# A change to a kernel

A Trainium2 kernel in raw Bass. Each change is traced through the code before it is run; then its result is given, and at the end why.

## The inputs

From the reference program:

~~~python
D_MODEL = 1024
BATCH = 1
SEQ = 1024
DEPTH = 1
DEC_BATCH = 8
DEC_SEQ = 4
PAST_LEN = 2048
PAGE_SIZE = 128
HEAD_DIM = 64
MIX_WIDTH = D_MODEL
DIFF_HEADS = MIX_WIDTH // (4 * HEAD_DIM)
DIFF_WIDTH = DIFF_HEADS * 2 * HEAD_DIM
DIL_WIDTH = MIX_WIDTH - DIFF_WIDTH
DIL_HEADS = DIL_WIDTH // HEAD_DIM
DIL_CONFIGS = ((128, 1), (512, 4), (2048, 16))
MAX_WINDOW = max(w for w, _ in DIL_CONFIGS)
PROJ_WIDTH = 3 * DIFF_WIDTH + 3 * DIL_WIDTH
ROPE_THETA = 10000.0
ATTN_SCALE = HEAD_DIM ** -0.5
Q_BLOCK = 128
N_KEYS = 128
N_EXPERTS = N_KEYS * N_KEYS
PEER_HEADS = 8
PEER_QDIM = 256
PEER_TOPK = 16
PEER_BLOCK = 128
NORM_EPS = 1e-6
SUBLN_EPS = 1e-5
NEG_INF = -1e30
kernel_name = "hymba_diffattn_dilated_peer_adaln_step"
_drawn_inputs = setup_inputs
def setup_inputs(seed: int = 0) -> dict:
    key = jax.random.key(seed)
    ks = jax.random.split(key, 24)
    f32 = jnp.float32
    n_pages = PAST_LEN // PAGE_SIZE
    n_used = DEC_BATCH * n_pages
    n_pool = n_used + max(1, n_used // 4)
    win_buf = min(MAX_WINDOW, PAST_LEN)
    def nrm(k, shape, s=1.0):
        return jax.random.normal(k, shape, f32) * s
    page_table = jax.random.permutation(ks[6], n_pool)[:n_used].reshape(DEC_BATCH, n_pages).astype(jnp.int32)
    return {
        "x_prompt": nrm(ks[0], (BATCH, SEQ, D_MODEL)),
        "x_sample": nrm(ks[1], (DEC_BATCH, DEC_SEQ, D_MODEL)),
        "cache_k_diff": nrm(ks[2], (DEPTH, n_pool, PAGE_SIZE, DIFF_HEADS, 2 * HEAD_DIM)),
        "cache_v_diff": nrm(ks[3], (DEPTH, n_pool, PAGE_SIZE, DIFF_HEADS, 2 * HEAD_DIM)),
        "state_k_win": nrm(ks[4], (DEPTH, DEC_BATCH, win_buf, DIL_HEADS, HEAD_DIM)),
        "state_v_win": nrm(ks[5], (DEPTH, DEC_BATCH, win_buf, DIL_HEADS, HEAD_DIM)),
        "page_table": page_table,
        "c_prompt": nrm(ks[7], (BATCH, D_MODEL)),
        "c_sample": nrm(ks[8], (DEC_BATCH, D_MODEL)),
        "ada_w": nrm(ks[9], (DEPTH, D_MODEL, 6 * D_MODEL), D_MODEL ** -0.5),
        "ada_b": nrm(ks[10], (DEPTH, 6 * D_MODEL), 0.01),
        "norm_attn_g": 1.0 + nrm(ks[11], (DEPTH, D_MODEL), 0.01),
        "norm_ffn_g": 1.0 + nrm(ks[12], (DEPTH, D_MODEL), 0.01),
        "w_in": nrm(ks[13], (DEPTH, D_MODEL, PROJ_WIDTH), D_MODEL ** -0.5),
        "w_o": nrm(ks[14], (DEPTH, MIX_WIDTH, D_MODEL), MIX_WIDTH ** -0.5),
        "diff_lambda": nrm(ks[15], (DEPTH, 4, HEAD_DIM), 0.1),
        "diff_subln_g": 1.0 + nrm(ks[16], (DEPTH, 2 * HEAD_DIM), 0.01),
        "peer_wq": nrm(ks[17], (DEPTH, D_MODEL, PEER_HEADS * PEER_QDIM), D_MODEL ** -0.5),
        "peer_keys": nrm(ks[18], (DEPTH, PEER_HEADS, 2, N_KEYS, PEER_QDIM // 2), (PEER_QDIM // 2) ** -0.5),
        "peer_u": nrm(ks[19], (DEPTH, N_EXPERTS, D_MODEL), D_MODEL ** -0.5),
        "peer_v": nrm(ks[20], (DEPTH, N_EXPERTS, D_MODEL), PEER_HEADS ** -0.5),
        "final_norm_g": 1.0 + nrm(ks[21], (D_MODEL,), 0.01),
    }
def setup_inputs(seed=0):
    import zlib
    import numpy as np
    out = dict(_drawn_inputs(seed))
    spreads = {}
    factors = {'ada_b': 3.217,
     'norm_attn_g': 6.442,
     'norm_ffn_g': 23.991,
     'diff_subln_g': 38.915,
     'final_norm_g': 29.862}
    for name, (base, spread) in spreads.items():
        noise = np.random.default_rng([zlib.crc32(name.encode()), seed]).standard_normal(out[name].shape)
        drawn = base * np.exp(spread * noise) if base else spread * noise
        out[name] = __import__('jax').numpy.asarray(drawn.astype(out[name].dtype))
    for name, factor in factors.items():
        out[name] = (out[name] * factor).astype(out[name].dtype)
    return out
~~~

## The kernel

This version passes the check below. Parts that the changes do not touch are left out, as marked.

~~~python
import math
from contextlib import ExitStack
import concourse.bass as bass
import numpy as np
from concourse import mybir
ACT = mybir.ActivationFunctionType
ALU = mybir.AluOpType
AX = mybir.AxisListType
F32 = mybir.dt.float32
F32R = mybir.dt.float32r
U32 = mybir.dt.uint32
I32 = mybir.dt.int32
ds = bass.ds
P = 128
D = 1024
KC = D // P
TP = 1024
NT = TP // P
NSEQ, SQ = 8, 4
TS = NSEQ * SQ
T = TP + TS
# ... lines 22 to 38 left out
ND = 5
DT = ND * P
NBD, WD = 2, DT // 2
GTK = T - DT
GP = NT - ND
STEPS = GP * P + TS
# ... lines 45 to 93 left out
def project(nc, io, keep):
# ... lines 95 to 101 left out
    BLOCKS = NMOD // PHASES
# ... lines 103 to 106 left out
    with ExitStack() as ctx:
# ... lines 108 to 176 left out
        def own_of(n):
            return slice(CUT * n, CUT * (n + 1))
# ... lines 179 to 182 left out
        def part(n):
            return slice(0, P) if tile(n) < NT else slice(P - TS, P)
# ... lines 185 to 190 left out
        with nc.Block() as block:
# ... lines 192 to 331 left out
            def _(pe):
# ... lines 333 to 350 left out
                def unit(n):
# ... lines 352 to 361 left out
                    cols = slice(i * P, (i + 1) * P) if i < NT else slice(T - P, T)
                    for k in range(KC):
# ... lines 364 to 367 left out
                        mm = split_product(nc, pj[:, n % BANKS], hi[:, k, cols], lo[:, k, cols], whi[:, gi % 2, k],
# ... lines 369 to 397 left out
            def _(v):
# ... lines 399 to 411 left out
                def scaled(n, k):
                    own = own_of(n)
                    if KC * n + k >= 2:
                        v.wait_ge(lo_done, KC * n + k - 1)
                    nc.vector.scalar_tensor_tensor(out=work[:, k % 2, own], in0=xT[:, k, own], scalar=keep.gs1[:, k, 0:1],
                                                   in1=rstd[:, own], op0=ALU.mult, op1=ALU.mult).then_inc(h_done, 1)
# ... lines 418 to 483 left out
                for n in range(2):
                    scaled(n, 0)
                    for k in range(KC):
                        if k + 1 < KC:
                            scaled(n, k + 1)
# ... lines 489 to 499 left out
            def _(pool):
                def low_w(m):
# ... lines 502 to 504 left out
                    ks_of = slice(half * HALF, (half + 1) * HALF)
# ... lines 506 to 519 left out
def load_pages(sp, io, keep, b):
    for p in range(PAGES):
        page = sp.value_load(keep.pages[0:1, b * PAGES + p:b * PAGES + p + 1], min_val=0,
                             max_val=io["kv_pages"].shape[0] - 1)
        sp.dma_start(keep.kv0[:, p], io["kv_pages"][ds(page, 1)].rearrange("a p n -> (a p) n")).then_inc(keep.kv0_in, 16)
def prompt_attn(nc, io, keep):
# ... lines 526 to 530 left out
    with ExitStack() as ctx:
# ... lines 532 to 559 left out
        win_out = [nc.alloc_semaphore(f"a_win_out{u}") for u in range(2)]
# ... lines 561 to 576 left out
        with nc.Block() as block:
            @block.sync
            def _(sp):
                sp.dma_start(bias[:], io["t_prompt_bias"]).then_inc(bias_in, 16)
                sp.dma_start(keep.pages[:], io["page_table"].rearrange("b g -> (b g)").unsqueeze(0)).then_inc(pages_in, 16)
                for j in range(CHUNKS):
                    g, c, u = j // CH, j % CH, j % 2
                    cols = slice(c * P, (c + 1) * P)
                    if j >= 2:
                        sp.wait_ge(turned, fill_qk[j - 2, 3] + 1)
                    for t in range(2):
                        sp.dma_start(qk[:, u, t], view[:, :, 3 * g + t, cols]).then_inc(qk_in[u], 16)
                    if j >= 2:
                        sp.wait_ge(mixed, NB * (j - 1))
                    sp.dma_start(vv[:, u], view[:, :, 3 * g + 2, cols]).then_inc(v_in[u], 16)
# ... lines 592 to 594 left out
            def _(pe):
# ... lines 596 to 606 left out
                def scores(t):
# ... lines 608 to 613 left out
                    for c0 in range(0, w, 512):
                        c1 = min(w, c0 + 512)
                        for s in range(2):
                            rows = slice(HD * s, HD * s + HD)
# ... lines 618 to 630 left out
                def mix(t):
# ... lines 632 to 637 left out
                    for k in range(i + 1):
# ... lines 639 to 641 left out
                        else:
                            for s in range(2):
                                rows = slice(HD * s, HD * s + HD)
# ... lines 645 to 736 left out
            def _(pool):
                with pool.Fori(0, WIN_SHARES // 2) as i:
                    for u in range(2):
                        copy_window(pool, io, "v", 2 * i + u).then_inc(win_out[u], 16)
                        pool.wait_ge(win_out[u], 16 * i + 16)
# ... lines 742 to 746 left out
def sample_attn(nc, io, keep):
# ... lines 748 to 753 left out
    with ExitStack() as ctx:
# ... lines 755 to 788 left out
        kv_in = [keep.kv0_in, nc.alloc_semaphore("s_kv1_in")]
# ... lines 790 to 810 left out
        with nc.Block() as block:
# ... lines 812 to 897 left out
            def _(v):
# ... lines 899 to 910 left out
                def unit(b, g):
                    u = 2 * b + g
                    col = slice(u, u + 1)
# ... lines 914 to 947 left out
                for c in range(CH):
# ... lines 949 to 953 left out
                    for s in range(2):
                        rows = slice(HD * s, HD * s + HD)
# ... lines 956 to 959 left out
            def _(act):
                for u in range(UNITS):
                    col = slice(u, u + 1)
# ... lines 963 to 973 left out
def mix_out(nc, io, keep):
    BLOCKS = (slice(DT, T), slice(0, WD), slice(WD, DT))
# ... lines 976 to 978 left out
    OWN = GP * P
    UNITS = NBL * KC
    HEADS = list(range(CH, KC)) + list(range(CH))
    with ExitStack() as ctx:
# ... lines 983 to 992 left out
        hr = sb("o_hr", [P, GP + 1, D])
# ... lines 994 to 1042 left out
        with nc.Block() as block:
            @block.sync
            def _(sp):
# ... lines 1046 to 1062 left out
                for b in range(NBL):
# ... lines 1064 to 1067 left out
                    if b == 1:
                        sp.wait_ge(h_rows, KC)
                        sp.dma_start(io["s_h"][0:GP].rearrange("g p d -> p g d"), hr[:, 0:GP]).then_inc(stored, 16)
                        for n in range(P // TS):
                            sp.dma_start(io["s_h"][GP, n * TS:(n + 1) * TS], hr[0:TS, GP]).then_inc(stored, 16)
                sp.wait_ge(stored, 16 * (2 * NBL + 1 + P // TS))
            @block.scalar
            def _(act):
# ... lines 1076 to 1101 left out
                def rows_away(k):
                    act.wait_ge(h_turned, k + 1)
                    cols = slice(k * P, (k + 1) * P)
                    pt = pB[:, bank_of(k)].rearrange("p (g n) -> p g n", n=P)
                    nc.scalar.activation(hr[:, 0:GP, cols], pt[:, 0:GP], ACT.Copy)
                    nc.scalar.activation(hr[0:TS, GP, cols], pt[0:TS, GP], ACT.Copy).then_inc(h_rows, 1)
# ... lines 1108 to 1161 left out
            def _(pe):
# ... lines 1163 to 1183 left out
                def turn(k):
# ... lines 1185 to 1190 left out
                    for g in range(GP):
                        nc.tensor.transpose(pt[:, g], hg[:, k % 2, g * P:(g + 1) * P], keep.ident[:])
                    nc.tensor.transpose(pt[0:TS, GP], late[:, k], keep.ident[:]).then_inc(h_turned, 1)
# ... lines 1194 to 1202 left out
                for c in range(CH):
                    for b in range(NBL):
# ... lines 1205 to 1207 left out
                        rows = slice(TS * c, TS * c + TS)
# ... lines 1209 to 1221 left out
            def _(v):
                def add(m):
# ... lines 1224 to 1232 left out
                    cols = slice(BLOCKS[b].start, BLOCKS[b].start + own(b))
                    nc.vector.scalar_tensor_tensor(out=row[:, cols], in0=pj[:, m % BANKS, 0:own(b)], scalar=gate[:, 0:1],
                                                   in1=row[:, cols], op0=ALU.mult, op1=ALU.add).then_inc(added, 1)
                def scaled(b, k):
                    m = KC * b + k
                    if m >= 2:
                        v.wait_ge(lo_done, m - 1)
                    if b == 0 and k >= 2:
                        v.wait_ge(hg_done, k - 1)
                    cols = slice(BLOCKS[b].start, BLOCKS[b].start + own(b))
                    nc.vector.scalar_tensor_tensor(out=part[:, m % 2, 0:own(b)], in0=keep.OT[:, place(k), cols],
                                                   scalar=keep.gs2[:, k, 0:1], in1=rstd[:, 0:own(b)], op0=ALU.mult,
                                                   op1=ALU.mult).then_inc(scaled_done, 1)
                def low(b, k):
                    m = KC * b + k
                    w = own(b)
                    v.wait_ge(scaled_done, m + 1)
                    v.wait_ge(hi_done, m + 1)
                    nc.vector.scalar_tensor_tensor(out=lo_of(b, k)[:, 0:w], in0=part[:, m % 2, 0:w],
                                                   scalar=keep.mod[:, SHIFT2 * KC + k, 0:1], in1=hi_of(b, k)[:, 0:w],
                                                   op0=ALU.add, op1=ALU.subtract).then_inc(lo_done, 1)
                def late_columns():
                    def seqs(ap):
                        return ap.rearrange("p k (b q) -> p k b q", b=NSEQ)
                    def each(vec):
                        return vec.unsqueeze(3).to_broadcast([P, vec.shape[1], NSEQ, SQ])
                    for n in (0, CH):
                        x = nc.vector.tensor_tensor(seqs(late[:, n:n + CH]), seqs(keep.OT[:, place(n):place(n) + CH, TP:T]),
                                                    each(keep.gs2[:, n:n + CH, 1:NCOND]), ALU.mult)
                    step(v, dve, x)
                    step(v, dve, nc.vector.tensor_tensor(late[:], late[:], rstd[:, OWN:GTK].unsqueeze(1)
                                                         .to_broadcast([P, KC, TS]), ALU.mult))
                    nc.vector.tensor_tensor(seqs(late[:]), seqs(late[:]),
                                            each(keep.mod[:, SHIFT2 * KC:(SHIFT2 + 1) * KC, 1:NCOND]), ALU.add
                                            ).then_inc(late_done, 1)
                    v.wait_ge(late_done, 1)
                step(v, dve, nc.vector.tensor_scalar(sub[:], keep.param[:, GSUB:GSUB + 1], (1.0 - LAM_INIT) / TS, None, ALU.mult))
                v.wait_ge(head_summed, CH)
                for b in range(NBL):
                    nc.vector.tensor_scalar(hrs[:, BLOCKS[b]], pB[:, b, 0:width(b)], 1.0 / P, SUBLN_EPS, ALU.mult, ALU.add
                                            ).then_inc(head_mean, 1)
                v.wait_ge(head_root, 1)
                nc.vector.reciprocal(hrs, hrs).then_inc(head_rstd, 1)
                for c in range(CH):
                    for b in range(NBL):
                        q = NBL * c + b
                        v.wait_ge(spread, q + 1)
                        head = keep.OT[:, c, BLOCKS[b]]
                        nc.vector.scalar_tensor_tensor(out=head, in0=head, scalar=sub[:], in1=pB[:, q % BANKS, 0:width(b)],
                                                       op0=ALU.mult, op1=ALU.mult).then_inc(normed, 1)
                for m in range(KC):
                    add(m)
                for b in range(NBL):
                    v.wait_ge(summed, KC * (b + 1))
                    nc.vector.tensor_scalar(rstd[:, 0:width(b)], pB[:, b, 0:width(b)], 1.0 / D, EPS, ALU.mult, ALU.add
                                            ).then_inc(mean_done, 1)
                    v.wait_ge(rooted, b + 1)
# ... lines 1290 to 1299 stand in the diff
                        nc.vector.tensor_tensor(keep.lo_g[:, :, OWN:GTK], late[:], keep.hi_g[:, :, OWN:GTK], ALU.subtract
                                                ).then_inc(late_lo, 1)
def split_product(nc, out, lhs_hi, lhs_lo, rhs_hi, rhs_lo, start, stop):
    nc.tensor.matmul(out, lhs_hi, rhs_hi, start=start, stop=False)
    nc.tensor.matmul(out, lhs_hi, rhs_lo, start=False, stop=False)
    return nc.tensor.matmul(out, lhs_lo, rhs_hi, start=False, stop=stop)
def peer_route(nc, io, keep):
    HALF = P // 2
    GT = 4
    SLOTS = 4
    BEST = 8
    NEAR, FEW = 4, 4
    CAND = NEAR * TOPK + (TOPK - NEAR) * FEW
    NGT = P // GT
    GROUPS = NGT // 2
    ORDER = list(range(ND, NT)) + list(range(ND)) + [NT]
    PLACE = {i: n for n, i in enumerate(ORDER)}
    WIDE = (GTK, DT)
    PER_TILE = WIN_SHARES // (ND - 1)
    COPY_EVERY = -(-NGT // PER_TILE)
    assert PER_TILE * (ND - 1) == WIN_SHARES and -(-NGT // COPY_EVERY) == PER_TILE
    with ExitStack() as ctx:
        def sb(name, shape, dt=F32):
            return ctx.enter_context(nc.sbuf_tensor(name, shape, dt))
        room = keep.OT[:].rearrange("p k t -> p (k t)")
        s, rest = (room[:, n * NHC * NK:(n + 1) * NHC * NK].rearrange("p (c n) -> p c n", n=NK) for n in range(2))
        hot1, hot2 = (room[:, n * NHC * NK:(n + 1) * NHC * NK].rearrange("p (s t n) -> p s t n", s=SLOTS, t=GT)
                      for n in range(2, 4))
        top = room[:, 4 * NHC * NK:4 * NHC * NK + NHC * TOPK].rearrange("p (c k) -> p c k", c=NHC)
        at = sb("r_at", [P, NHC, TOPK], U32)
        atf = at[:].bitcast(F32)
        sums = sb("r_sums", [P, PH, TOPK * TOPK])
        best = sb("r_best", [P, PH, TOPK])
        place = sb("r_place", [P, PH, TOPK], U32)
        part = sb("r_part", [P, 4, PH * TOPK], U32)
        partf = sb("r_partf", [P, 4, PH * TOPK])
        far = sb("r_far", [P, PH * TOPK])
        pick = sb("r_pick", [P, 3, PH * TOPK])
        den = sb("r_den", [P, PH])
        rden = sb("r_rden", [P, PH])
        pickT = sb("r_pickT", [P, 4, P])
        off = sb("r_off", [P, 2, 2, NK])
        second = sb("r_second", [P, SLOTS, GT])
        wh = sb("q_wh", [P, 2, KC, P], F32R)
        wl = sb("q_wl", [P, 2, KC, P], F32R)
        G = sb("r_G", [P, 2, NK, HALF])
        spare = G[:].rearrange("p h i t -> p (h i t)")
        wq = spare[:, 0:2 * D].rearrange("p (u k n) -> p u k n", u=2, k=KC)
        keysT = spare[:, 2 * D:2 * D + NHC * NK].rearrange("p (c n) -> p c n", c=NHC)
        at0 = 2 * D + NHC * NK
        qT = spare[:, at0:at0 + 2 * DT].rearrange("p (u t) -> p u t", u=2)
# ... lines 1351 to 1377 left out
        g_stored = keep.g_stored
        sample_done = nc.alloc_semaphore("r_sample_done")
# ... lines 1380 to 1387 left out
        with nc.Block() as block:
            @block.sync
            def _(sp):
# ... lines 1391 to 1400 left out
                for x in range(2 * NHC):
# ... lines 1402 to 1406 left out
                    if x < NHC:
                        sp.dma_start(io["s_s"][DT:TP, c].rearrange("(i p) n -> p i n", p=P), S[:, x % 2, 0:GP]
                                     ).then_inc(s_stored[x % 2], 16)
                        sp.dma_start(io["s_s"][TP:T, c], S[0:TS, x % 2, GP]).then_inc(s_stored[x % 2], 16)
# ... lines 1411 to 1421 left out
                def store(i):
                    for h in range(2):
                        sp.wait_ge(g_out, NGT * i + GROUPS * (h + 1))
                        sp.dma_start(gview[:, :, i * P + HALF * h:i * P + HALF * (h + 1)], G[:, h]).then_inc(g_stored[h], 16)
                for n in range(GP, len(ORDER)):
                    load(n)
                    if n >= GP + 2:
                        store(n - GP - 2)
                store(ND - 1)
            @block.vector
            def _(v):
                def rows(i, g):
# ... lines 1434 to 1436 left out
                    for t in range(GT - 1):
                        col = slice(GT * g + t, GT * g + t + 1)
# ... lines 1439 to 1441 left out
                def search(i, between):
# ... lines 1443 to 1464 left out
                    for a, b, lo, hi in ((slice(0, NEAR), TOPK, 0, NEAR * TOPK), (slice(NEAR, TOPK), FEW, NEAR * TOPK, CAND)):
# ... lines 1466 to 1525 left out
                def gather_list(i):
                    w, t = width(i), i - ND
                    wgt, scale = total(i)
                    idx = keep.g_idx[:, t * P:(t + 1) * P] if w == P else keep.s_idx[:]
# ... lines 1530 to 1533 left out
                    else:
                        x.then_inc(sample_done, 1)
# ... lines 1536 to 1539 left out
                    else:
                        x.then_inc(sample_done, 1)
# ... lines 1542 to 1568 left out
            def _(act):
                def scores_away(x):
# ... lines 1571 to 1577 left out
                    else:
                        nc.scalar.activation(S[:, u, 0:GP], pS[:, u, 0:GP], ACT.Copy)
                        nc.scalar.activation(S[0:TS, u, GP], pS[0:TS, u, GP], ACT.Copy).then_inc(s_out, 1)
# ... lines 1581 to 1583 left out
                        act.wait_ge(scored, x - 1)
                    if x >= NHC:
                        nc.scalar.activation(qT[:, x % 2].rearrange("p (b w) -> p b w", b=NBD), pq[:, x % 2, :, 0:WD],
                                             ACT.Copy).then_inc(q_out, 1)
                    else:
                        nc.scalar.activation(qT[:, x % 2, 0:GTK], pq[:, x % 2, 0, 0:GTK], ACT.Copy).then_inc(q_out, 1)
                def exps(i):
                    w, n = width(i), PLACE[i]
                    act.wait_ge(shifted, n + 1)
                    nc.scalar.activation(pick[0:w, 2], pick[0:w, 2], ACT.Exp).then_inc(exp_done, 1)
                for x in range(2 * NHC):
                    queries_away(x)
                    if x:
                        scores_away(x - 1)
                    if x in (NHC + 6, NHC + 11):
                        exps(ND if x == NHC + 6 else ND + 1)
                scores_away(2 * NHC - 1)
                exps(ND + 2)
                def make(i, g):
                    u = g % SLOTS
                    col = slice(GT * g + GT - 1, GT * g + GT)
                    for n in range(2):
                        x = nc.scalar.activation(off[:, n, g % 2], keep.iota[:], ACT.Abs, scale=-1.0, bias=pickT[:, n, col])
                    x.then_inc(off_done, 1)
                    act.wait_ge(off_done, NGT * i + g + 1)
                    if NGT * i + g >= SLOTS:
                        act.wait_ge(spread, NGT * i + g - SLOTS + 1)
                    nc.scalar.activation(hot1[:, u, GT - 1], off[:, 0, g % 2], ACT.Relu, scale=pickT[:, 3, col],
                                         bias=pickT[:, 2, col])
                    nc.scalar.activation(hot2[:, u, GT - 1], off[:, 1, g % 2], ACT.Relu, scale=-1.0,
                                         bias=keep.ones[:, 0:1]).then_inc(last_done, 1)
                def leave(i, g):
                    h, at = g // GROUPS, GT * (g % GROUPS)
                    act.wait_ge(spread, NGT * i + g + 1)
                    if i:
                        act.wait_ge(g_stored[h], 16 * i)
                    nc.scalar.activation(G[:, h, :, at:at + GT], pG[:, g % SLOTS].rearrange("p t i -> p i t"),
                                         ACT.Copy).then_inc(g_out, 1)
                for i in range(ND):
                    exps(i)
                    act.wait_ge(pick_out, i + 1)
                    for g in range(SLOTS):
                        make(i, g)
                    for g in range(NGT):
                        leave(i, g)
                        if g + SLOTS < NGT:
                            make(i, g + SLOTS)
                        if i < ND - 1 and g % COPY_EVERY == 0:
                            copy_window(act, io, "k", PER_TILE * i + g // COPY_EVERY).then_inc(keep.win_out, 16)
                        if i == ND - 1 and g == NGT - SLOTS:
                            exps(NT)
# ... lines 1635 to 1641 stand in the diff
                for x in range(2 * NHC):
                    u = x % 2
                    pool.wait_ge(wq_in[u], 16 * (x // 2) + 16)
                    if x >= 2:
                        pool.wait_ge(queried, x - 1)
                    nc.gpsimd.tensor_copy(wh[:, u], wq[:, u]).then_inc(hi_done, 1)
                    pool.wait_ge(hi_done, x + 1)
                    nc.gpsimd.tensor_tensor(wl[:, u], wq[:, u], wh[:, u], ALU.subtract).then_inc(lo_done, 1)
                for i in range(ND):
                    pool.wait_ge(pick_out, i + 1)
                    for q in range(NGT // SLOTS):
                        g0 = SLOTS * q
                        done = NGT * i + g0
                        if done:
                            pool.wait_ge(hot2_done, done)
                        nc.gpsimd.tensor_copy(second[:].rearrange("p s t -> p (s t)"),
                                              pickT[:, 1, GT * g0:GT * (g0 + SLOTS)]).then_inc(second_done, 1)
                        pool.wait_ge(second_done, NGT // SLOTS * i + q + 1)
                        for u in range(SLOTS):
                            if done + u >= SLOTS:
                                pool.wait_ge(spread, done + u - SLOTS + 1)
                            for t in range(GT - 1):
# ... lines 1664 to 1669 stand in the diff
                    u = x % 2
                    pe.wait_ge(lo_done, x + 1)
                    if x >= 2:
                        pe.wait_ge(q_out, x - 1)
                    if x < NHC:
                        for k in range(KC):
                            mm = split_product(nc, pq[:, u, 0, 0:GTK], wh[:, u, k], wl[:, u, k], keep.hi_g[:, k],
                                               keep.lo_g[:, k], k == 0, k == KC - 1)
                    else:
                        for b in range(NBD):
                            cols = slice(b * WD, (b + 1) * WD)
                            for k in range(KC):
                                mm = split_product(nc, pq[:, u, b, 0:WD], wh[:, u, k], wl[:, u, k], keep.hi_d[:, k, cols],
                                                   keep.lo_d[:, k, cols], k == 0, k == KC - 1)
                    mm.then_inc(queried, 1)
                def scores(x):
                    u, c = x % 2, x % NHC
                    pe.wait_ge(q_out, x + 1)
                    if x >= NHC:
                        pe.wait_ge(s_out, x)
                    elif x >= 2:
                        pe.wait_ge(s_out, x - 1)
                    for i in range(ND if x >= NHC else GP + 1):
                        w = P if x >= NHC or i < GP else TS
                        mm = nc.tensor.matmul(pS[0:w, u if i < 4 else 2, i % 4], qT[:, u, i * P:i * P + w], keysT[:, c],
                                              start=True, stop=True)
                    mm.then_inc(scored, 1)
                pe.wait_ge(keys_in, 16)
                for x in range(2 * NHC):
                    queries(x)
                    if x:
                        scores(x - 1)
                scores(2 * NHC - 1)
                for i in range(ND):
                    pe.wait_ge(picked, i + 1)
                    for n in range(3):
                        x = nc.tensor.transpose(pp[:, n * P:(n + 1) * P], pick[:, n], keep.ident[:])
                    x.then_inc(pick_turned, 1)
                    for g in range(NGT):
                        u, done = g % SLOTS, NGT * i + g
                        pe.wait_ge(hot1_done, done + 1)
                        pe.wait_ge(hot2_done, done + 1)
                        pe.wait_ge(last_done, done + 1)
                        if done >= SLOTS:
                            pe.wait_ge(g_out, done - SLOTS + 1)
                        else:
                            pe.wait_ge(q_out, 2 * NHC)
                        for t in range(GT):
                            x = nc.tensor.matmul(pG[:, u, t], hot2[:, u, t], hot1[:, u, t], start=True, stop=True)
                        x.then_inc(spread, 1)
CQ = 4
NQ = NK // CQ
# ... lines 1722 to 1725 left out
def peer_experts(nc, io, keep):
    with ExitStack() as ctx:
# ... lines 1728 to 1777 left out
        NR = 2 * STEPS // NQ
        assert NR * NQ == 2 * STEPS
# ... lines 1780 to 1784 left out
        def dots_of(j):
            return None if j and j % 2 == 0 else (j + 1) // 2 if j + 1 < 2 * STEPS else None
        def sums_of(j):
            return (j // 2 - 1 if j and j % 2 == 0 else STEPS - 1 if j == 2 * STEPS - 1 else None)
        def row(view, c):
            return view[ds(c, 1)].rearrange("a e d -> (a e) d")
        def tile_of(s):
            return min(s // P, GP)
        def first_of(s):
            return s % P == 0 and s // P <= GP
        def last_of(s):
            return s == STEPS - 1 or (s % P == P - 1 and s // P < GP)
        with nc.Block() as block:
            @block.sync
            def _(sp):
                for u in range(2):
                    sp.dma_start(vv[:, u], vview[u]).then_inc(v_in[u], 16)
                for n in range(2):
                    sp.wait_ge(keep.g_stored[n], 16 * ND)
# ... lines 1804 to 1815 left out
            def _(pe):
                pe.sem_inc(p_done, 2)
                pe.sem_inc(added, SUMS)
                def dot(i, c):
                    pe.wait_ge(ul_done, CQ * i + c + 1)
                    for b in range(NBD):
                        m = NBD * c + b
                        pe.wait_ge(p_done, DOTS * i + m + 1)
                        cols = slice(b * WD, (b + 1) * WD)
                        for k in range(KC):
                            x = split_product(nc, pa[:, m % 2, 0:WD], uh[:, c % 2, k], ul[:, c % 2, k],
                                              keep.hi_d[:, k, cols], keep.lo_d[:, k, cols], k == 0, k == KC - 1)
                        x.then_inc(dotted, 1)
                def out(i):
                    pe.wait_ge(vl_done, CQ * i + CQ)
                    for b in range(NBD):
                        cols = slice(b * WD, (b + 1) * WD)
                        pe.wait_ge(pl_done, DOTS * i + NBD * (CQ - 2) + b + 1)
                        for k in range(KC):
                            n = KC * b + k
                            pe.wait_ge(added, OUTS * i + n + 1)
                            for c in range(CQ):
                                if k == 0 and c == CQ - 1:
                                    pe.wait_ge(pl_done, DOTS * i + NBD * (CQ - 1) + b + 1)
                                x = split_product(nc, po[:, n % SUMS, 0:WD], vh[:, c, k * P:(k + 1) * P],
                                                  vl[:, c, k * P:(k + 1) * P], ph[:, c, cols], pl[:, c, cols],
# ... lines 1842 to 1848 left out
            def _(act):
# ... lines 1850 to 1870 left out
                def h_copy(t):
                    act.wait_ge(h_in, 16 * t + 16)
                    nc.scalar.activation(h[:], hrow, ACT.Copy).then_inc(h_ready, 1)
                    if t < GP:
                        act.wait_ge(h_ready, t + 1)
                        h_load(t + 1)
                def weigh(s):
                    r = slice(s % RING, s % RING + 1)
# ... lines 1879 to 1882 left out
                def gathers(i, slot):
                    for j in share(slot):
                        s = dots_of(NR * i + j)
                        if s is not None:
                            weigh(s)
                            if last_of(s) and s < STEPS - 1:
# ... lines 1889 to 1916 left out
                act.wait_ge(grow_out, 16 * (GP + 1))
            @block.vector
            def _(v):
# ... lines 1920 to 1945 left out
                        s = sums_of(NR * i + j)
                        if s is not None:
                            row_sum(s)
                def weigh(i, m):
                    n = DOTS * i + m
                    c, b = m // NBD, m % NBD
                    cols = slice(b * WD, (b + 1) * WD)
                    ops = share(m)
                    v.wait_ge(g_in[c % 2], 16 * ((CQ * i + c) // 2) + 16)
                    v.wait_ge(gelu_done, n + 1)
                    nc.vector.tensor_tensor(act_out[:, m % 2], pa[:, m % 2, 0:WD], G[:, c % 2, cols], ALU.mult).then_inc(p_done, 1)
                    gathers(i, ops[:1])
                    v.wait_ge(ph_done, n + 1)
                    nc.vector.tensor_tensor(pl[:, c, cols], act_out[:, m % 2], ph[:, c, cols], ALU.subtract).then_inc(pl_done, 1)
                    gathers(i, ops[1:])
                def add(i, n):
                    b, k = n // KC, n % KC
                    cols = slice(b * WD, (b + 1) * WD)
                    v.wait_ge(summed, OUTS * i + n + 1)
                    if i:
                        v.wait_ge(added, OUTS * (i - 1) + n + 1 + SUMS)
                        x = nc.vector.tensor_tensor(acc[:, k, cols], po[:, n % SUMS, 0:WD], acc[:, k, cols], ALU.add)
                    else:
                        x = nc.vector.tensor_copy(acc[:, k, cols], po[:, n % SUMS, 0:WD])
                    x.then_inc(added, 1)
                for i in range(NQ):
                    for m in range(DOTS):
                        weigh(i, m)
                    for n in range(OUTS):
                        add(i, n)
                        gathers(i, share(DOTS + n))
            @block.gpsimd
            def _(pool):
                def low_u(c):
                    pool.wait_ge(uh_done, c + 1)
                    nc.gpsimd.tensor_tensor(ul[:, c % 2], uu[:, c % 2], uh[:, c % 2], ALU.subtract).then_inc(ul_done, 1)
                def low_v(c):
                    pool.wait_ge(vh_done, c + 1)
                    nc.gpsimd.tensor_tensor(vl[:, c % CQ], vv[:, c % 2], vh[:, c % CQ], ALU.subtract).then_inc(vl_done, 1)
                def gather(s):
                    if s >= RING:
                        pool.wait_ge(row_added, s - RING + 1)
                    nc.gpsimd.indirect_dma_start(uv[:, s % RING], None, io["peer_uv"],
                                                 bass.IndirectOffsetOnAxis(ap=keep.g_idx[:, s:s + 1], axis=0),
                                                 ).then_inc(uv_in[s % RING], 16)
                def gathers(i, slot):
                    for j in share(slot):
                        s = sums_of(NR * i + j)
                        if s is not None and s + RING < STEPS:
                            gather(s + RING)
                low_u(0)
                low_u(1)
                for n in range(2):
                    pool.wait_ge(keep.g_stored[n], 16 * ND)
                pool.wait_ge(keep.spread_out, 2 * 16 * (P // TS))
                for s in range(RING):
                    gather(s)
                for i in range(NQ):
                    for m in range(DOTS):
                        if m % NBD == 1 and m // NBD < 2:
                            low_u(CQ * i + 2 + m // NBD)
                        if m in V_AT:
                            low_v(CQ * i + V_AT.index(m))
                        gathers(i, m)
                    for n in range(OUTS):
                        if n in (0, 2) and i + 1 < NQ:
                            low_u(CQ * (i + 1) + n // 2)
                        gathers(i, DOTS + n)
def finish(nc, io, keep):
    with ExitStack() as ctx:
        def sb(name, shape, dt=F32):
            return ctx.enter_context(nc.sbuf_tensor(name, shape, dt))
        xT = sb("f_xT", [P, KC, T])
        sq = sb("f_sq", [P, 2, T])
        rstd = sb("f_rstd", [P, T])
        y = sb("f_y", [P, 2, D])
        small = sb("f_small", [P, KC, TS])
        rows = sb("f_rows", [P, GP + 1, D])
        gsel = sb("f_gsel", [P, TS])
        pg = ctx.enter_context(nc.psum_tensor("f_pg", [P, 2, 512], F32))
        ps = ctx.enter_context(nc.psum_tensor("f_ps", [P, NBK, 512], F32))
        pt = ctx.enter_context(nc.psum_tensor("f_pt", [P, 2, 512], F32))
        x_in = nc.alloc_semaphore("f_x_in")
        rows_in = nc.alloc_semaphore("f_rows_in")
        rows_turned = nc.alloc_semaphore("f_rows_turned")
        added = nc.alloc_semaphore("f_added")
        squared = nc.alloc_semaphore("f_squared")
        summed = nc.alloc_semaphore("f_summed")
        mean_done = nc.alloc_semaphore("f_mean_done")
        rooted = nc.alloc_semaphore("f_rooted")
        normed = nc.alloc_semaphore("f_normed")
        turned = nc.alloc_semaphore("f_turned")
        y_out = [nc.alloc_semaphore(f"f_y_out{n}") for n in range(2)]
        stored = [nc.alloc_semaphore(f"f_stored{n}") for n in range(2)]
        dve = Steps(nc, "f_dve")
        GF = NMOD + 2 * KC
        def y_rows(i):
            return io["y_prompt"][0, i * P:(i + 1) * P, :] if i < NT else io["y_sample"].rearrange("b q d -> (b q) d")
        with nc.Block() as block:
            @block.sync
            def _(sp):
                sp.dma_start(rows[:], io["s_go"].rearrange("g p d -> p g d")).then_inc(rows_in, 16)
                sp.dma_start(gsel[:], io["t_gsel"]).then_inc(rows_in, 16)
                sp.dma_start(xT[:], io["s_x"]).then_inc(x_in, 16)
                for i in range(NT + 1):
                    for n in range(2):
                        sp.wait_ge(y_out[n], i + 1)
                    sp.dma_start(y_rows(i), y[0:(P if i < NT else TS), i % 2]).then_inc(stored[i % 2], 16)
                for n in range(2):
                    sp.wait_ge(stored[n], 16 * ((NT + 2 - n) // 2))
                sp.wait_ge(keep.win_out, 16 * WIN_SHARES)
            @block.vector
            def _(v):
                v.wait_ge(x_in, 16)
                for k in range(KC):
# ... lines 2061 to 2064 left out
                    step(v, dve, nc.vector.tensor_tensor(by_seq(small[:, k]), by_seq(pg[:, k % 2, GP * P:GTK]),
                                                         seq_bcast(gate[:, 1:NCOND]), ALU.mult))
                    nc.vector.tensor_tensor(xT[:, k, TP:T], xT[:, k, TP:T], small[:, k], ALU.add)
                    nc.vector.scalar_tensor_tensor(out=xT[:, k, DT:TP], in0=pg[:, k % 2, 0:GP * P], scalar=gate[:, 0:1],
# ... lines 2069 to 2101 left out
            def _(pe):
                pe.wait_ge(rows_in, 32)
                def turn_rows(k):
                    if k >= 2:
                        pe.wait_ge(added, k - 1)
                    cols = slice(k * P, (k + 1) * P)
                    for g in range(GP):
                        nc.tensor.transpose(pg[:, k % 2, g * P:(g + 1) * P], rows[:, g, cols], keep.ident[:])
                    nc.tensor.matmul(pg[:, k % 2, GP * P:GTK], rows[:, GP, cols], gsel[:], start=True, stop=True
# ... lines 2111 to 2127 left out
                            pe.wait_ge(y_out[n], i)
                        for k in range(4):
                            x = nc.tensor.transpose(pt[0:w, n, k * P:(k + 1) * P], xT[:, 4 * n + k, i * P:i * P + w],
                                                    keep.ident[:])
                        x.then_inc(turned, 1)
def key_value_tables(inputs):
    def turned(k):
        n = k.shape[:-3]
        k = k.reshape(n + (P, CH, P))
        return np.moveaxis(k, -3, -1).swapaxes(-3, -2).reshape(n + (P, GROUP))
    k, v = (np.asarray(inputs[n])[0] for n in ("cache_k_diff", "cache_v_diff"))
    pages = np.concatenate([turned(k), v.reshape(len(v), P, GROUP)], axis=2)
    k, v = (np.asarray(inputs[n])[0].reshape(NSEQ, PAGES, P, 2 * CH, HD) for n in ("state_k_win", "state_v_win"))
    state = np.concatenate([turned(k), v.reshape(NSEQ, PAGES, P, GROUP)], axis=3)
    return pages, np.ascontiguousarray(state.swapaxes(1, 2))
class Keep:
    pass
def run_stage(nc, io, keep, stage):
    before = nc.snapshot_sems()
    stage(nc, io, keep)
    nc.clear_and_free_semaphores(nc.allocated_since(before))
    nc.all_engine_barrier()
def build(nc, io):
    keep = Keep()
    with ExitStack() as ctx:
        def sb(name, shape, dt=F32):
            return ctx.enter_context(nc.sbuf_tensor(name, shape, dt))
        keep.ident = sb("k_ident", [P, P])
        keep.ones = sb("k_ones", [P, P])
        keep.iota = sb("k_iota", [P, NK])
        keep.param = sb("k_param", [P, NMOD + 3 * KC + 1])
        keep.mod = sb("k_mod", [P, NMOD, NCOND])
        keep.gs1 = sb("k_gs1", [P, KC, NCOND])
        keep.gs2 = sb("k_gs2", [P, KC, NCOND])
        keep.neglam = sb("k_neglam", [P, 1])
        keep.halves = sb("k_halves", [P, 2])
        keep.sign = sb("k_sign", [P, 2])
        keep.OT = sb("k_OT", [P, KC, T])
        keep.kv0_in = nc.alloc_semaphore("k_kv0_in")
        run_stage(nc, io, keep, project)
        with nc.sbuf_tensor("k_pages", [1, NSEQ * PAGES], I32) as keep.pages, \
                nc.sbuf_tensor("k_kv0", [P, PAGES, 2 * GROUP], F32) as keep.kv0:
            for stage in (prompt_attn, sample_attn):
                run_stage(nc, io, keep, stage)
        room = keep.OT[:].rearrange("p k t -> p (k t)")
        keep.acc = room[:, 0:KC * DT].rearrange("p (k t) -> p k t", k=KC)
        keep.rest = room[:, KC * DT:KC * T]
        keep.hi_d = sb("k_hi_d", [P, KC, DT], F32R)
        keep.lo_d = sb("k_lo_d", [P, KC, DT], F32R)
        keep.g_idx = sb("k_g_idx", [P, STEPS], I32)
        keep.g_w = sb("k_g_w", [P, STEPS])
        keep.s_idx = sb("k_s_idx", [TS, PH * TOPK], I32)
        keep.s_w = sb("k_s_w", [TS, PH * TOPK])
        keep.g_stored = [nc.alloc_semaphore(f"k_g_stored{n}") for n in range(2)]
        keep.spread_out = nc.alloc_semaphore("k_spread_out")
        keep.win_out = nc.alloc_semaphore("k_win_out")
        with ExitStack() as few:
            keep.hi_g = few.enter_context(nc.sbuf_tensor("k_hi_g", [P, KC, GTK], F32R))
            keep.lo_g = few.enter_context(nc.sbuf_tensor("k_lo_g", [P, KC, GTK], F32R))
            for stage in (mix_out, peer_route):
                run_stage(nc, io, keep, stage)
        for stage in (peer_experts, finish):
            run_stage(nc, io, keep, stage)
        nc.clear_and_free_semaphores(keep.g_stored + [keep.spread_out, keep.win_out, keep.kv0_in])
INPUTS = ["x_prompt", "x_sample", "state_k_win", "state_v_win", "page_table",
          "c_prompt", "c_sample", "ada_w", "ada_b", "norm_attn_g", "norm_ffn_g", "w_in", "diff_lambda",
          "diff_subln_g", "final_norm_g"]
OUTPUTS = {
    "y_prompt": (1, TP, D), "y_sample": (NSEQ, SQ, D),
    "k_diff_prompt": (1, 1, TP, 4, 128), "v_diff_prompt": (1, 1, TP, 4, 128),
    "k_win_prompt": (1, 1, TP, 8, 64), "v_win_prompt": (1, 1, TP, 8, 64),
    "k_diff_sample": (1, NSEQ, SQ, 4, 128), "v_diff_sample": (1, NSEQ, SQ, 4, 128),
    "k_win_sample": (1, NSEQ, PAST, 8, 64), "v_win_sample": (1, NSEQ, PAST, 8, 64),
}
SCRATCH = {"s_proj": (T, PROJ), "s_x": (P, KC, T), "s_s": (T, NHC, NK), "s_g": (NK, NK, DT),
           "s_h": (GP + 1, P, D), "s_go": (GP + 1, P, D)}
def kernel(**inputs):
    import concourse.bacc as bacc
    from concourse.bass_utils import run_bass_kernel_spmd
    nc = bacc.Bacc("TRN2", target_bir_lowering=False, num_devices=1)
    arrays = {name: np.ascontiguousarray(inputs[name]) for name in INPUTS} | host_tables()
    x = np.concatenate([np.asarray(inputs["x_prompt"])[0], np.asarray(inputs["x_sample"]).reshape(TS, D)])
    arrays["wo_t"] = np.ascontiguousarray(np.asarray(inputs["w_o"])[0].reshape(KC, P, KC, P).transpose(2, 1, 0, 3))
    arrays["x_t"] = np.ascontiguousarray(x.T.reshape(KC, P, T).swapaxes(0, 1))
    wq, keys = np.asarray(inputs["peer_wq"])[0], np.asarray(inputs["peer_keys"])[0]
    arrays["wq_t"] = np.ascontiguousarray(wq.reshape(KC, P, NHC, P).transpose(2, 1, 0, 3))
    arrays["keys_t"] = np.ascontiguousarray(keys.reshape(NHC, NK, P).transpose(2, 0, 1))
    arrays["kv_pages"], arrays["kv_state"] = key_value_tables(inputs)
    u, v = inputs["peer_u"][0], inputs["peer_v"][0]
    arrays["peer_ut"] = np.ascontiguousarray(np.asarray(u).reshape(NK, NK, KC, P).transpose(0, 3, 2, 1))
    arrays["peer_uv"] = np.concatenate([np.asarray(u), np.asarray(v)], axis=1)
    io = {name: nc.dram_tensor(name, a.shape, mybir.dt.from_np(a.dtype), kind="ExternalInput").ap()
          for name, a in arrays.items()}
    for name, shape in OUTPUTS.items():
        io[name] = nc.dram_tensor(name, shape, F32, kind="ExternalOutput").ap()
    for name, shape in SCRATCH.items():
        io[name] = nc.dram_tensor(name, shape, F32).ap()
    build(nc, io)
    got = run_bass_kernel_spmd(nc, [arrays], core_ids=[0]).results[0]
    return tuple(got[name] for name in OUTPUTS)
~~~

## The check

Each version is built for the chip and then run in the instruction-level simulator with its race detector on. The run must end, and the outputs must be finite and agree with the reference within bounds. A version can fail by a data race, a semaphore race, a deadlock, NaN or inf, wrong values, a read of memory that it has not written, or a refusal by the build. The simulator fills memory that was never written with NaN and refuses most reads of bytes that still belong to an earlier tile.

## Change 1, to the kernel above

~~~diff
--- before.py
+++ after.py
@@ -1290,10 +1290,12 @@
                     step(v, dve, nc.vector.reciprocal(rstd[:, 0:width(b)], rstd[:, 0:width(b)]))
                     if b == 0:
                         late_columns()
+                    scaled(b, 0)
                     for k in range(KC):
-                        scaled(b, k)
                         if b + 1 < NBL:
                             add(KC * (b + 1) + k)
+                        if k + 1 < KC:
+                            scaled(b, k + 1)
                         low(b, k)
                     if b == 0:
                         v.wait_ge(late_hi, 1)
@@ -1635,7 +1637,6 @@
                 act.wait_ge(sample_done, 2)
                 for n in range(P // TS):
                     cols = slice(n * TS, (n + 1) * TS)
-                    act.dma_start(keep.g_idx[cols, GP * P:STEPS], keep.s_idx[:, cols]).then_inc(keep.spread_out, 16)
                     act.dma_start(keep.g_w[cols, GP * P:STEPS], keep.s_w[:, cols]).then_inc(keep.spread_out, 16)
             @block.gpsimd
             def _(pool):
@@ -1664,6 +1665,10 @@
                                 x = nc.gpsimd.tensor_scalar(hot2[:, u, t], keep.iota[:], second[:, u, t:t + 1], None,
                                                             ALU.is_equal)
                             x.then_inc(hot2_done, 1)
+                pool.wait_ge(sample_done, 1)
+                for n in range(P // TS):
+                    cols = slice(n * TS, (n + 1) * TS)
+                    pool.dma_start(keep.g_idx[cols, GP * P:STEPS], keep.s_idx[:, cols]).then_inc(keep.spread_out, 16)
             @block.tensor
             def _(pe):
                 def queries(x):
~~~

### Trace

1. The hunks, in order.
- Hunk 1 (`mix_out`, VectorE): `scaled(b, 0)` goes before the loop, and `scaled(b, k + 1)` is issued before `low(b, k)`. It touches `part[:, m % 2]`, `keep.OT`, `rstd`, `scaled_done`, `lo_done`, `hi_done` and `hg_done`.
- Hunk 2 (`peer_route`, ScalarE): the four DMAs `keep.s_idx` to `keep.g_idx` on `keep.spread_out` are removed. The `g_w` DMAs and `act.wait_ge(sample_done, 2)` stay.
- Hunk 3 (`peer_route`, GpSimd): the same four DMAs are added behind `pool.wait_ge(sample_done, 1)`.

2. Hunk 1, new VectorE order. KC = 8, and `BLOCKS` has 3 entries. For b = 0 the order is scaled(0,0), add(8), scaled(0,1), low(0,0), add(9), scaled(0,2), low(0,1), and so on to add(15), low(0,7). `scaled` still runs for m = 0 to 23 in rising order, so every `scaled_done` value keeps its meaning.

3. Can `v.wait_ge(lo_done, m - 1)` in `scaled` block on an instruction behind it?
- scaled(0,1): m = 1, no wait.
- scaled(0,2): m = 2, needs 1, given by low(0,0) in the previous trip.
- scaled(1,0): m = 8, needs 7, and 8 lows have been issued.
- scaled(1,1): m = 9, needs 8, given by low(0,7).
- scaled(2,7): m = 23, needs 22, given by low m = 21, issued in trip k = 5.

Each producer stands earlier in the queue.

4. Is a `part` slot overwritten early? scaled(m) writes slot m % 2, last used by m - 2. low(m - 2) reads it and is covered by `lo_done >= m - 1`. The producer of `hi_done` for m - 2 finished before that low, through `v.wait_ge(hi_done, m + 1)`. For b = 0, `v.wait_ge(hg_done, k - 1)` covers the `hg` step of k - 2. scaled(0,2) now waits for `hg_done >= 1` before low(0,1) instead of after it. The lines that raise `hg_done` are left out. The read in `low` keeps `v.wait_ge(scaled_done, m + 1)`, so the slot is closed on both sides.

5. Does `add` now sit badly beside `scaled`? add(KC*(b+1)+k) writes columns of `BLOCKS[b+1]`, while scaled(b, k+1) reads `keep.OT` at `BLOCKS[b]`. The ranges are 640:1056, 0:320 and 320:640, which are disjoint. `rstd` is written through `step(v, dve, ...)` before scaled(b, 0). All eight `scaled` reads of it finish before low(b, 7) passes `scaled_done >= 8b + 8`, and that precedes the next block's write.

6. Hunks 2 and 3, counts and operands. P // TS = 4. Four `g_w` DMAs and four `g_idx` DMAs of 16 each make 128, which equals `pool.wait_ge(keep.spread_out, 2 * 16 * (P // TS))` in `peer_experts`. The destination `g_idx[cols, 384:416]` and the source `s_idx[:, cols]` are both 32 by 32 I32 in SBUF, a plain copy that GpSimd may issue. `spread_out` is now raised from both the ScalarE queue and the GpSimd queue. The Trainium skill does not say whether one semaphore may take increments from a hardware and a software descriptor queue together. Its only printed wait is the full total.

7. Is `keep.s_idx` written when `sample_done` reaches 1? In `gather_list`, `idx = keep.g_idx[...] if w == P else keep.s_idx[:]` is formed first. Two branches follow, each `x.then_inc(sample_done, 1)`, near lines 1535 and 1541. Both are on VectorE and run only for the sample tile, so the semaphore takes the values 1 and then 2. The Trainium skill page "PSUM — Partial Sum Buffer" states that the VectorE queue is strict FIFO and that an engine-attached increment fires on completion of its instruction. Value 1 therefore belongs to the first of the two instructions. The lines that define each `x` are left out. The printed order puts `idx` directly before the first increment, and nothing printed writes `s_idx` later.

8. Can a wait for 1 be met by another increment? Only one engine raises `sample_done`, by 1 each time. The DMA hazard of partial counts, given in the Trainium skill page "DMA: Bandwidth & Descriptors", concerns DMA increments and does not reach this wait. ScalarE still waits for 2 before reading `s_w`.

9. Can GpSimd's new wait deadlock? It comes after the last `hot2_done` increment (i = 4, done + u = 159), so no GpSimd compute work is behind it. The sample list follows `exps(NT)`, which ScalarE issues at i = 4, g = 28, needing only `spread` values that GpSimd feeds earlier. The chain ends without a cycle.

10. Neighbours of the new writes. Columns 384:416 of `g_idx` are disjoint from VectorE's writes at `t * P:(t + 1) * P` for t = 0 to 2. The first reader, `gather`, runs after the wait for 128. `spread_out` is allocated in `build` before `run_stage`, so it survives the stage's clear, and `s_idx` stays allocated.

11. Weighing. Hunk 1 closes on `lo_done >= m - 1` and `scaled_done >= m + 1`. The riskiest new access is GpSimd's DMA read of `keep.s_idx`, closed by `pool.wait_ge(sample_done, 1)`, the first increment after `idx` is formed. The remaining doubts are the unprinted lines under that increment and the semaphore shared by two kinds of queue. No printed line shows a fault, so the version is expected to pass.

Verdict before the run: it passes the check (chance of passing: 62 in 100).

### Result

The version failed with a semaphore race.

~~~text
SemaphoreRace: Activation (I-14530) increments semaphore 103:k_spread_out from 64 to 80 and is not ordered after Pool (I-18195)'s wait for it >= 64, which can be met by Pool (I-15455) (incremented it to 16), Pool (I-15456) (incremented it to 32), Pool (I-15457) (incremented it to 48), Pool (I-15458) (incremented it to 64) and also by Pool (I-15456) (incremented it to 32), Pool (I-15457) (incremented it to 48), Pool (I-15458) (incremented it to 64) and this update: on hardware the wait may pass after either.
~~~

## Trying a fix

The message sets a Pool wait for `k_spread_out` >= 64 against an Activation increment from 64 to 80. Pool's four `g_idx` DMAs give 4 * 16 = 64. The printed wait asks for 128, so this one is likely a drain of Pool's own DMAs, added where `peer_route` ends. Hunks 2 and 3 set the fault off: Pool and ScalarE raise one semaphore with no order between them, so one `g_w` DMA and three of Pool's can also make 64. A repair must order ScalarE's increments after Pool's four. A wait for 64 before the `g_w` DMAs does so and keeps the total of 128; a second semaphore would change that total, on which a left-out wait may rest. No other printed semaphore shows this mix.

~~~diff
--- before.py
+++ after.py
@@ -1636,4 +1636,5 @@
                             exps(NT)
                 act.wait_ge(sample_done, 2)
+                act.wait_ge(keep.spread_out, 16 * (P // TS))
                 for n in range(P // TS):
                     cols = slice(n * TS, (n + 1) * TS)
~~~

Only Pool's four DMAs can now bring `spread_out` to 64, and all ScalarE increments follow them, so both waits for 64 have one meaning and the wait for 128 still counts all eight. The new wait stands behind every `make`, `leave` and `exps`, so Pool needs nothing behind it and no cycle forms. The risks are a drain that counts differently from what is supposed, and a fault in hunk 1's left-out `hg_done` lines that this race hid. Chance of passing: 84 in 100.

The patched version stopped with an error in the simulator.

~~~text
RuntimeError: Attempt to update semaphore #103 k_spread_out but it's being used by a software dma
~~~

### A second try, on top of the first

The first patch fell short: the race is no longer reported, but its order did not make the sharing legal. The new message refuses an update of `k_spread_out` because a software DMA is using it. Hunk 3 issues the `g_idx` DMAs from GpSimd, the software descriptor path, and ScalarE's `g_w` DMAs still raise the same semaphore through the hardware path. No wait between them changes that. The repair must give Pool's four DMAs a semaphore of their own. A new `keep.idx_out`, allocated and freed in `build` because `peer_experts` reads it in a later stage, does so. ScalarE keeps `keep.spread_out`; each reaches 4 * 16 = 64, so the printed wait for 128 becomes two waits for 64. ScalarE's added wait must go.

~~~diff
--- before.py
+++ after.py
@@ -1636,5 +1636,4 @@
                             exps(NT)
                 act.wait_ge(sample_done, 2)
-                act.wait_ge(keep.spread_out, 16 * (P // TS))
                 for n in range(P // TS):
                     cols = slice(n * TS, (n + 1) * TS)
@@ -1670,5 +1669,5 @@
                 for n in range(P // TS):
                     cols = slice(n * TS, (n + 1) * TS)
-                    pool.dma_start(keep.g_idx[cols, GP * P:STEPS], keep.s_idx[:, cols]).then_inc(keep.spread_out, 16)
+                    pool.dma_start(keep.g_idx[cols, GP * P:STEPS], keep.s_idx[:, cols]).then_inc(keep.idx_out, 16)
             @block.tensor
             def _(pe):
@@ -2004,5 +2003,6 @@
                 for n in range(2):
                     pool.wait_ge(keep.g_stored[n], 16 * ND)
-                pool.wait_ge(keep.spread_out, 2 * 16 * (P // TS))
+                pool.wait_ge(keep.spread_out, 16 * (P // TS))
+                pool.wait_ge(keep.idx_out, 16 * (P // TS))
                 for s in range(RING):
                     gather(s)
@@ -2187,4 +2187,5 @@
         keep.g_stored = [nc.alloc_semaphore(f"k_g_stored{n}") for n in range(2)]
         keep.spread_out = nc.alloc_semaphore("k_spread_out")
+        keep.idx_out = nc.alloc_semaphore("k_idx_out")
         keep.win_out = nc.alloc_semaphore("k_win_out")
         with ExitStack() as few:
@@ -2195,5 +2196,5 @@
         for stage in (peer_experts, finish):
             run_stage(nc, io, keep, stage)
-        nc.clear_and_free_semaphores(keep.g_stored + [keep.spread_out, keep.win_out, keep.kv0_in])
+        nc.clear_and_free_semaphores(keep.g_stored + [keep.spread_out, keep.idx_out, keep.win_out, keep.kv0_in])
 INPUTS = ["x_prompt", "x_sample", "state_k_win", "state_v_win", "page_table",
           "c_prompt", "c_sample", "ada_w", "ada_b", "norm_attn_g", "norm_ffn_g", "w_in", "diff_lambda",
~~~

Only Pool raises `idx_out` and only ScalarE raises `spread_out`, so neither mixes the two kinds of DMA and each wait for 64 is a full total. `gather` still starts after both lists have landed. The risks are a left-out wait on `spread_out` for 128, which would never be met, the one additional semaphore held across stages, and a later fault that the simulator had not reached. All look small beside the fault that is closed. Chance of passing: 88 in 100.

The patched version passed the check.

The run confirms that one semaphore per queue passes the check, and that no left-out wait needs 128 on `spread_out`; it was not run on a chip. The patch cures the fault and gives up nothing of the change. Hunk 1 was not tested alone. The first try's drain and its left-out wait were guesses. Both tries said "must" where other repairs exist: a separate semaphore closes the race without the order that the first try asked for, and issuing all eight DMAs from one engine would also keep the two kinds of DMA off one semaphore (not run). "The race is no longer reported" does not show it gone, since that run stopped on an error. No other place needs mending.

## Why change 1 failed

Two rules decide the case. The first comes from the race message: a wait for at least a count is ambiguous when an increment that it did not count is ordered neither after the wait nor after the increments that it counted, and can help to meet the wait in place of one of them.

The second comes from the first try's run: the simulator refuses another engine's update of a semaphore that a software DMA is using. ScalarE's `g_w` DMAs are likely the update refused, though that message names no engine. An added wait orders them but leaves them on the same semaphore.

Before the change all eight DMAs came from ScalarE, so GpSimd had no share of its own to wait for, and no software DMA used `spread_out`.

Harm on a chip is not settled (not run). The smaller wait could pass early, but `gather` stood behind the full 128, and what the smaller wait guards is not printed.

The trace in hindsight. Step 6 reached the place and let it go. It noted that `spread_out` was now raised from two queues, then closed with "Its only printed wait is the full total." That is true of the printed code, but the step took it to mean that no wait below 128 existed. Step 11 listed "the semaphore shared by two kinds of queue" as a doubt and still forecast a pass.

The code did show four increments from each of two unordered queues, so any wait for one queue's share would be ambiguous. Step 8 looked at the hazard of partial DMA counts only for `sample_done`, where it does not apply, and not for `spread_out`, where it does. Keeping one semaphore for each queue would have met both messages.

The counts in steps 3, 5, 6 and 9 hold on a recount. Step 9's "needing only `spread` values" is too narrow, since `exps` waits for `shifted` and `leave` also for `g_stored[h]`, but the patched version keeps GpSimd's wait and passed. It also keeps hunk 1.

To carry over. When DMAs move to the GpSimd queue, give them a semaphore that no other engine raises. If they share one, a wait for GpSimd's share alone can be met by the other engine's increments, and the simulator may refuse the sharing even where a wait orders it. A printed wait for the full total did not close that here.
